# A change to a kernel

A Trainium2 kernel in raw Bass. Each change is traced through the code before it is run; then its result is given, and at the end why.

## The inputs

From the reference program:

~~~python
D_MODEL = 1024
BATCH = 1
SEQ = 256
DEPTH = 2
N_MIXERS = 4
N_MEM = 256
HEAD_DIM = 64
MEM_HEADS = 4
MEM_WIDTH = MEM_HEADS * HEAD_DIM
MLA_HEADS = 12
MLA_Q_LORA = 384
MLA_KV_LORA = 256
MLA_NOPE = 64
MLA_ROPE = 32
MLA_V = 64
ROPE_THETA = 10000.0
Q_BLOCK = 128
A_IN = MLA_Q_LORA + MLA_KV_LORA + MLA_ROPE + MEM_WIDTH
A_OUT = MLA_HEADS * MLA_V + MEM_WIDTH
DIL_GROUPS = ((128, 1), (512, 4), (2048, 16))
DIL_HEADS = 8
DIL_BLOCK = 64
DIL_QKV = len(DIL_GROUPS) * 3 * DIL_HEADS * HEAD_DIM
B_IN = DIL_QKV + MEM_WIDTH
B_OUT = DIL_HEADS * HEAD_DIM + MEM_WIDTH
ALIBI_MAX = 8.0
CONV_CH = 768
CONV_WIDTH = 31
C_IN = 2 * CONV_CH + MEM_WIDTH
C_OUT = CONV_CH + MEM_WIDTH
SC_CH = 768
SC_WIDTH = 3
D_IN = 3 * SC_CH + MEM_WIDTH
D_OUT = SC_CH + MEM_WIDTH
D_FF = 2816
EPS = 1e-6
NEG = -1e30
kernel_name = "hybrid_interleaved_mla_dilated_conformer_shortconv_encoder"
_drawn_inputs = setup_inputs
def setup_inputs(seed: int = 0) -> dict:
    key = jax.random.key(seed)
    ks = jax.random.split(key, 32)
    f32 = jnp.float32
    def w(k, shape, fan_in):
        return jax.random.normal(k, shape, f32) * fan_in ** -0.5
    def gain(k, shape):
        return 1.0 + 0.05 * jax.random.normal(k, shape, f32)
    na, nb_, nc, nd = _n_uses(0), _n_uses(1), _n_uses(2), _n_uses(3)
    offset = jax.random.randint(ks[2], (BATCH, 1), 0, 4096, dtype=jnp.int32)
    positions = offset + jnp.arange(SEQ, dtype=jnp.int32)[None, :]
    return {
        "x": jax.random.normal(ks[0], (BATCH, SEQ, D_MODEL), f32),
        "mem": jax.random.normal(ks[1], (BATCH, N_MEM, D_MODEL), f32),
        "positions": positions,
        "norm_g": gain(ks[3], (DEPTH, 7, D_MODEL)),
        "ffn_w_gate": w(ks[4], (DEPTH, 2, D_MODEL, D_FF), D_MODEL),
        "ffn_w_up": w(ks[5], (DEPTH, 2, D_MODEL, D_FF), D_MODEL),
        "ffn_w_down": w(ks[6], (DEPTH, 2, D_FF, D_MODEL), D_FF),
        "mem_w_kv": w(ks[7], (DEPTH, D_MODEL, 2 * MEM_WIDTH), D_MODEL),
        "a_w_in": w(ks[8], (na, D_MODEL, A_IN), D_MODEL),
        "a_q_norm": gain(ks[9], (na, MLA_Q_LORA)),
        "a_kv_norm": gain(ks[10], (na, MLA_KV_LORA)),
        "a_w_uq": w(ks[11], (na, MLA_Q_LORA, MLA_HEADS * (MLA_NOPE + MLA_ROPE)), MLA_Q_LORA),
        "a_w_ukv": w(ks[12], (na, MLA_KV_LORA, MLA_HEADS * (MLA_NOPE + MLA_V)), MLA_KV_LORA),
        "a_w_out": w(ks[13], (na, A_OUT, D_MODEL), A_OUT),
        "b_w_in": w(ks[14], (nb_, D_MODEL, B_IN), D_MODEL),
        "b_w_out": w(ks[15], (nb_, B_OUT, D_MODEL), B_OUT),
        "c_w_in": w(ks[16], (nc, D_MODEL, C_IN), D_MODEL),
        "c_conv_w": w(ks[17], (nc, CONV_WIDTH, CONV_CH), CONV_WIDTH),
        "c_conv_b": 0.02 * jax.random.normal(ks[18], (nc, CONV_CH), f32),
        "c_ln_g": gain(ks[19], (nc, CONV_CH)),
        "c_ln_b": 0.02 * jax.random.normal(ks[20], (nc, CONV_CH), f32),
        "c_w_out": w(ks[21], (nc, C_OUT, D_MODEL), C_OUT),
        "d_w_in": w(ks[22], (nd, D_MODEL, D_IN), D_MODEL),
        "d_conv_w": w(ks[23], (nd, SC_WIDTH, SC_CH), SC_WIDTH),
        "d_w_out": w(ks[24], (nd, D_OUT, D_MODEL), D_OUT),
    }
def setup_inputs(seed=0):
    import zlib
    import numpy as np
    out = dict(_drawn_inputs(seed))
    spreads = {}
    factors = {}
    for name, (base, spread) in spreads.items():
        noise = np.random.default_rng([zlib.crc32(name.encode()), seed]).standard_normal(out[name].shape)
        drawn = base * np.exp(spread * noise) if base else spread * noise
        out[name] = __import__('jax').numpy.asarray(drawn.astype(out[name].dtype))
    for name, factor in factors.items():
        out[name] = (out[name] * factor).astype(out[name].dtype)
    return out
~~~

## The kernel

This version passes the check below. Parts that the changes do not touch are left out, as marked.

~~~python
from contextlib import ExitStack
import numpy as np
import concourse.bass as bass
from concourse import mybir
F32 = mybir.dt.float32
F32R = mybir.dt.float32r
I32 = mybir.dt.int32
ALU = mybir.AluOpType
ACT = mybir.ActivationFunctionType
AX_X = mybir.AxisListType.X
P = 128
D = 1024
KT = D // P
SEQ = 256
NT = SEQ // P
NMEM = 256
# ... lines 17 to 19 left out
HD = 64
# ... lines 21 to 23 left out
QK = NOPE + ROPE
# ... lines 25 to 31 left out
RING = 3
LOOKAHEAD = 2
# ... lines 34 to 36 left out
FILLERS = (0, 2, 1, 1, 0, 0)
COUNTS = (FFN_PIECES, MIX0_PIECES, FFN_PIECES + 1, FFN_PIECES + 1, MIX1_PIECES, FFN_PIECES)
BASES = tuple(sum(COUNTS[:s]) for s in range(len(COUNTS)))
PIECES = sum(COUNTS)
FFNS = {0: 0, 2: 1, 3: 2, 5: 3}
# ... lines 42 to 47 stand in the diff
TP2 = float(np.float32(np.float64(2 * np.pi - TP1) // 2.0 ** -21 * 2.0 ** -21))
TP3 = float(2 * np.pi - TP1 - TP2)
ROUND = float(1.5 * 2 ** 23)
# ... lines 51 to 54 left out
          (0, 1, 0, 0), (1, 0, 1, 0), (0, 0, 1, 0), (0, 1, 0, 0), (0, 1, 0, 0), (0, 1, 0, 0),
          (0, 0, 1, 0), (0, 1, 0, 0), (0, 1, 0, 0), (0, 1, 0, 0), (0, 0, 0, 0), (0, 1, 1, 1)]
# ... lines 57 to 62 stand in the diff
G_KV = G_Q + QL // P
G_N = G_KV + KVL // P
def build(nc, x_in, mem_in, pos_in, stream, gcols, grows, consts, out):
    with ExitStack() as ctx:
# ... lines 67 to 74 left out
        work = sb("work", [P, NT, D])
        junk = sb("junk", [P, D])
        h_hi = sb("h_hi", [P, KT, SEQ], F32R)
        h_lo = sb("h_lo", [P, KT, SEQ], F32R)
        memT = sb("memT", [P, KT, NMEM])
        m_hi = sb("m_hi", [P, KT, NMEM], F32R)
        m_lo = sb("m_lo", [P, KT, NMEM], F32R)
        a_hi = sb("a_hi", [P, 4, SEQ], F32R)
        a_lo = sb("a_lo", [P, 4, SEQ], F32R)
        kmT = sb("kmT", [P, 2, NMEM])
        vm = sb("vm", [P, 2, MEM_HEADS * HD])
        qmT = sb("qmT", [P, 2, SEQ])
# ... lines 87 to 91 left out
        ang = sb("ang", [P, NT, 6, 16])
        cc = sb("cc", [P, NT, 32])
        ss = sb("ss", [P, NT, 32])
# ... lines 95 to 106 left out
        ps = ctx.enter_context(nc.psum_tensor("ps", [P, 8, 512], F32))
# ... lines 108 to 126 left out
        ident = cst[:, C_ID:C_ID + P]
# ... lines 128 to 132 left out
        ident_in, consts_in, gcol_in, mem_in_s, pos_s = (sem(n) for n in (
# ... lines 134 to 136 left out
        half_set, rope_step, rope_sin, rope_ready = (sem(n) for n in (
            "half_set", "rope_step", "rope_sin", "rope_ready"))
        ms_ready, ve_ready, rstd_ready = sem("ms_ready"), sem("ve_ready"), sem("rstd_ready")
        x_ready, xn_a, xn_d, xT_done, h_hi_ready, h_lo_ready = (sem(n) for n in (
            "x_ready", "xn_a", "xn_d", "xT_done", "h_hi_ready", "h_lo_ready"))
        y_done, yg_done = sem("y_done"), sem("yg_done")
        memn_ready, memT_done, memT_ready = sem("memn_ready"), sem("memT_done"), sem("memT_ready")
# ... lines 144 to 158 left out
        def gain(layer, r, kt):
            c = (layer * 7 + r) * KT + kt
            return gcol[:, c:c + 1]
# ... lines 162 to 169 left out
        for s in range(len(BASES)):
# ... lines 171 to 175 left out
            return rstd[:, k:k + 1], k + 1
        def parts_of(key):
            return 1 if key[0] in ("cq", "ckv") else 2
        def sums_before(k):
            return sum(parts_of(key) for key in SQUARES[:k])
        def y_of(s, t):
            return (y_done, s + 1) if t == 0 else (w_used, BASES[s] + COUNTS[s])
        def up_of(c):
            return (up_done, c // 2 + 1) if c % 2 == 0 else (w_used, BASES[1] + 7 + c // 2)
        def chunk(c):
# ... lines 186 to 194 left out
        def evacuated(k):
            count = sum(2 if STEPS1[i][0] == "qk" else 1 for i in range(k % 2, k + 1, 2))
            return (z1_a, z1_d)[k % 2], count
# ... lines 198 to 200 left out
        def _(sp):
            for t in range(NT):
                sp.dma_start(x[:, t, :], x_in[t]).then_inc(x_in_s[t], 16)
            sp.dma_start(cst[:, 0:P], consts[:, 0:P]).then_inc(ident_in, 16)
            sp.dma_start(gcol[:, :], gcols).then_inc(gcol_in, 16)
# ... lines 206 to 213 left out
            sp.wait_ge(xT_done, NT * KT // 2)
            for t in range(NT):
                sp.dma_start(work[:, t, :], mem_in[t]).then_inc(mem_in_s, 16)
            for s, base in enumerate(BASES):
                a = base + 6
                start = RING if s == 0 else BASES[s - 1] + 6
# ... lines 220 to 235 left out
            for t in range(NT):
                for b in range(2):
                    cols = slice(b * D // 2, (b + 1) * D // 2)
                    sp.wait_ge(x_ready, 2 * (NT * (len(BASES) - 1) + t) + b + 1)
                    sp.dma_start(out[t][:, cols], x[:, t, cols]).then_inc(out_done, 16)
            sp.wait_ge(out_done, 16 * NT * 2)
        @block.gpsimd
        def _(pool):
# ... lines 244 to 246 left out
            def link(ins):
                steps[0] += 1
                ins.then_inc(rope_step, 1)
                pool.wait_ge(rope_step, steps[0])
            def rotary_angles():
# ... lines 252 to 273 left out
                pool.wait_ge(rope_sin, 2)
                pool.tensor_copy(cc[:, :, 16:32], cc[:, :, 0:16]).then_inc(rope_ready, 1)
                pool.tensor_scalar(ss[:, :, 0:16], ss[:, :, 16:32], -1.0, None, ALU.mult).then_inc(rope_ready, 1)
# ... lines 277 to 298 left out
        def _(act):
            def mean_square(key, src, scale, half=0):
# ... lines 301 to 305 left out
                act.activation(junk[:, c:c + src.shape[-1]], src, ACT.Square, scale=scale,
                               accum_out=stat_ms[:, k, half:half + 1]).then_inc(ms_ready, 1)
            def normalise(s, t):
                r, ready = root_of(("x", s, t))
                act.wait_ge(rstd_ready, ready)
                act.activation(work[:, t, 0:D // 2], x[:, t, 0:D // 2], ACT.Copy, scale=r).then_inc(xn_a, 1)
            def split(n, slot, count, half=None):
                if half != 1:
                    act.wait_ge(w_landed[slot], 16 * count)
                    if not isinstance(n, int) or n >= RING:
                        act.wait_ge(w_used, n - (RING - 1))
                c = slice(0, PIECE) if half is None else slice(half * PIECE // 2, (half + 1) * PIECE // 2)
                act.activation(w_hi[:, slot, c], raw[:, slot, c],
                               ACT.Copy).then_inc(hi_ready, 2 if half is None else 1)
            def ahead(n, half=None):
                n += LOOKAHEAD
                if n < PIECES:
                    split(n, n % RING, n // RING + 1, half)
            def mean_square_x(s, t):
                for b in range(2):
                    if s == 0:
                        act.wait_ge(x_in_s[t], 16)
# ... lines 328 to 339 stand in the diff
                for t in range(NT):
                    act.wait_ge(*y_of(s, t))
                    for b in range(2):
                        if b:
# ... lines 344 to 358 stand in the diff
                    act.wait_ge(a_done, F - 1)
                act.activation(silu_g[:, f % 2, :], ps[:, GU_BANK[s] + f % 2, 0:SEQ], ACT.Silu).then_inc(silu_done, 1)
            def act_hi(F, f, slot, used):
                act.wait_ge(a_done, F + 1)
# ... lines 363 to 375 stand in the diff
                act.wait_ge(memT_ready, KT // 2)
                for kt in range(KT):
                    act.activation(m_hi[:, kt, :], memT[:, kt, :], ACT.Copy,
                                   scale=gain(layer, 6, kt)).then_inc(m_hi_ready, 1)
            def ffn(s):
                base, F0 = BASES[s] + FILLERS[s], FT * FFNS[s]
# ... lines 382 to 396 stand in the diff
                    r = (base - 1 + LOOKAHEAD) % RING
                    q = (base - 1 + LOOKAHEAD) // RING
                    act_hi(F - 1, 1, 1, None)
                    split(n + 2, r, c + q + 1)
                    silu(s, F, 0)
                    split(n + 3, (r + 1) % RING, c + q + 1 + (r + 1) // RING)
                    act_hi(F, 0, 0, n + 2)
# ... lines 404 to 409 stand in the diff
                n = base + 3 * last - 1
                act_hi(F0 + FT - 3, 1, 1, None)
                ahead(n)
                silu(s, F0 + FT - 2, 0)
                act_hi(F0 + FT - 2, 0, 2, None)
                ahead(n + 1)
                silu(s, F0 + FT - 1, 1)
                act_hi(F0 + FT - 1, 1, 3, None)
                ahead(n + 2)
                post_norm(s)
            unit = [0]
            def tick(s, count=1):
                u0, units = UNITS[s]
                for i in range(unit[0], unit[0] + count):
                    if 2 <= i < len(units) + 2:
                        kind, h, t = units[i - 2]
                        u = u0 + i - 2
                        n = 512 if kind == "dil" else SEQ
# ... lines 428 to 430 left out
                        act.activation(probT[:, i % 2, 0:n], ps[:, PT_BANK, 0:n],
                                       ACT.Copy).then_inc(pT_ready, 1)
                    if i < len(units):
                        kind, h, t = units[i]
                        u = u0 + i
                        n = 512 if kind == "dil" else SEQ
# ... lines 437 to 439 left out
                        src = sbias[:, i % 2, :] if kind == "dil" else ps[:, S_BANK + i % 2, 0:SEQ]
                        act.activation(prob[:, i % 2, 0:n], src, ACT.Exp, bias=neg_max[:, u:u + 1],
                                       accum_out=den[:, u:u + 1]).then_inc(p_done, 1)
                unit[0] += count
            def beside(s, n, ticks):
                ahead(n, 0)
                tick(s, ticks[0])
                ahead(n, 1)
                tick(s, sum(ticks[1:]))
            def out_hi(s, g):
# ... lines 450 to 452 left out
                act.activation(dst, ps[:, PT_BANK, :], ACT.Copy).then_inc(oh_hi, 1)
# ... lines 454 to 458 left out
            def mem_keys(s):
                act.wait_ge(w_used, BASES[s] + 1)
                act.activation(kmT[:, :, :].rearrange("p a b -> p (a b)"), ps[:, Y_BANK[s - 1], :],
                               ACT.Copy).then_inc(km_ready, 1)
            def mixer0():
# ... lines 464 to 472 left out
                act.activation(qmT[:, :, :].rearrange("p a b -> p (a b)"), ps[:, 4, :], ACT.Copy,
                               scale=HD ** -0.5).then_inc(qm_ready, 1)
                act.wait_ge(latT_done, 1)
                for c in range(5):
                    g = gcol[:, (G_Q + c):(G_Q + c + 1)]
                    act.activation(m_hi[:, c, :], ps[:, 5 + c // 2, c % 2 * SEQ:(c % 2 + 1) * SEQ], ACT.Copy,
                                   scale=g).then_inc(lat_hi, 1)
                def take(c):
# ... lines 481 to 486 left out
                    act.activation(tok[:, c % 4, :, 0:own].rearrange("p (b h) n -> p b h n", b=2),
                                   src[:, :, :, 0:own], ACT.Copy).then_inc(tok_a, 1)
                def turned(c):
# ... lines 490 to 492 left out
                    act.activation(dst.rearrange("p (b h) n -> p b h n", b=2),
                                   ps[0:QK, 2 * t:2 * t + 2, 0:3 * P].rearrange("p b (h n) -> p b h n", h=3),
                                   ACT.Copy, scale=QK ** -0.5 if is_q else 1.0).then_inc(tokT_a, 1)
                tick(s)
                for piece, ticks in enumerate(TICKS0):
# ... lines 498 to 507 left out
                mem_gain(1)
                out_his(s, base + 10, TICKS0_OUT)
                post_norm(s)
            def mixer1():
                s, base = 4, BASES[4]
                ahead(base)
                act.wait_ge(w_used, base + 1)
                act.activation(qmT[:, :, :].rearrange("p a b -> p (a b)"), ps[:, 0, :], ACT.Copy,
                               scale=HD ** -0.5).then_inc(qm_ready, 1)
                for j, (kind, g, p) in enumerate(STEPS1):
# ... lines 518 to 524 left out
                    if j % 2 == 0:
                        act.wait_ge(w_used, n + 1)
                        if kind == "qk":
                            act.activation(q1T[:, g, p, :], ps[:, b, 0:SEQ], ACT.Copy,
                                           scale=HD ** -0.5).then_inc(z1_a, 1)
                            act.activation(k1T[:, g, p, :], ps[:, b, SEQ:2 * SEQ], ACT.Copy).then_inc(z1_a, 1)
                        else:
                            dst, src = value_rows(kind, p, b)
                            act.activation(dst, src, ACT.Copy).then_inc(z1_a, 1)
                out_his(s, base + 19, TICKS1_OUT)
                post_norm(s)
# ... lines 536 to 550 stand in the diff
                elif s == 4:
                    mixer1()
                else:
                    ffn(s)
        @block.vector
        def _(dve):
            def split(n, slot, half=None):
                dve.wait_ge(hi_ready, 2 * n + (1 if half == 0 else 2))
                c = slice(0, PIECE) if half is None else slice(half * PIECE // 2, (half + 1) * PIECE // 2)
                dve.tensor_tensor(w_lo[:, slot, c], raw[:, slot, c], w_hi[:, slot, c].bitcast(F32),
                                  ALU.subtract).then_inc(lo_ready, 2 if half is None else 1)
            def ahead(n, half=None):
                n += LOOKAHEAD
                if n < PIECES:
                    split(n, n % RING, half)
            def normalise(s, t):
# ... lines 567 to 580 stand in the diff
                for t in range(NT):
                    r, ready = root_of(("y", s, t))
                    squared = sums_before(ready - 1)
                    dve.wait_ge(g_row_in, 16 * (s + 1))
                    for b in (1, 0):
                        half = slice(b * D // 2, (b + 1) * D // 2)
# ... lines 587 to 590 left out
                        dve.tensor_tensor(work[:, t, half], ps[:, Y_BANK[s] + 2 * t + b, :], g_row[:, half],
                                          ALU.mult).then_inc(yg_done, 1)
                    if s < 5 and t == NT - 1:
                        normalise(s + 1, 0)
                    dve.wait_ge(yg_done, 2 * (NT * s + t + 1))
                    dve.wait_ge(rstd_ready, ready)
                    for b in range(2):
                        half = slice(b * D // 2, (b + 1) * D // 2)
# ... lines 599 to 607 stand in the diff
                if not isinstance(F, int) or F >= 2:
                    dve.wait_ge(a_hi_ready, F - 1)
                dve.tensor_tensor(act_f[:, f % 2, :], silu_g[:, f % 2, :], ps[:, GU_BANK[s] + 2 + f % 2, 0:SEQ],
                                  ALU.mult).then_inc(a_done, 1)
            def act_lo(F, f, slot):
                dve.wait_ge(a_hi_ready, F + 1)
                dve.tensor_tensor(a_lo[:, slot, :], act_f[:, f % 2, :], a_hi[:, slot, :].bitcast(F32),
                                  ALU.subtract).then_inc(a_lo_ready, 1)
            def mem_norm():
                for t in range(NT):
                    r, ready = root_of(("mem", 0, t))
                    dve.wait_ge(rstd_ready, ready)
                    dve.tensor_scalar(work[:, t, :], work[:, t, :], r, None,
                                      ALU.mult).then_inc(memn_ready, 1)
            def mem_gain(layer):
                for kt in range(KT):
                    dve.wait_ge(m_hi_ready, KT * layer + kt + 1)
                    dve.scalar_tensor_tensor(m_lo[:, kt, :], memT[:, kt, :], gain(layer, 6, kt),
                                             m_hi[:, kt, :].bitcast(F32), ALU.mult,
                                             ALU.subtract).then_inc(m_lo_ready, 1)
            def ffn(s):
                base, F0 = BASES[s] + FILLERS[s], FT * FFNS[s]
                ahead(base)
                act_mul(s, F0, 0, base)
                if s == 0:
                    mem_norm()
# ... lines 634 to 641 stand in the diff
                    r = (base - 1 + LOOKAHEAD) % RING
                    act_lo(F - 1, 1, 1)
                    split(n + 2, r)
                    act_mul(s, F, 0, n)
                    split(n + 3, (r + 1) % RING)
                    act_lo(F, 0, 0)
# ... lines 648 to 653 stand in the diff
                n = base + 3 * last - 1
                act_lo(F0 + FT - 3, 1, 1)
                ahead(n)
                act_mul(s, F0 + FT - 2, 0, n)
                act_lo(F0 + FT - 2, 0, 2)
                ahead(n + 1)
                act_mul(s, F0 + FT - 1, 1, n + 1)
                act_lo(F0 + FT - 1, 1, 3)
                ahead(n + 2)
                post_norm(s)
            def mem_values(s):
                n, b = (BASES[1] + 2, 1) if s == 1 else (BASES[3] + 1, Y_BANK[2])
# ... lines 666 to 668 left out
            def tick(s, count=1):
                u0, units = UNITS[s]
                for i in range(unit[0], unit[0] + count):
                    if i < len(units):
# ... lines 673 to 675 left out
                        src = ps[:, S_BANK + i % 2, 0:SEQ]
                        if kind == "dil":
                            if i >= 2:
                                dve.wait_ge(p_done, u - 1)
                            dve.scalar_tensor_tensor(sbias[:, i % 2, :], dist[:, t, :], -(ALIBI_STEP ** (h + 1)),
                                                     ps[:, S_BANK + i % 2, :], ALU.mult, ALU.add).then_inc(sb_done, 1)
# ... lines 682 to 685 left out
                    if 3 <= i < len(units) + 3:
# ... lines 687 to 691 left out
                        dve.tensor_scalar(work[:, t, c:c + HD], ps[:, O_BANK, 0:HD], rden[:, u:u + 1], None,
                                          ALU.mult).then_inc(o_ready, 1)
# ... lines 694 to 704 left out
            def out_lo(s, g):
# ... lines 706 to 709 left out
                dve.tensor_tensor(lo, ps[:, PT_BANK, :], hi.bitcast(F32), ALU.subtract).then_inc(oh_lo, 1)
# ... lines 711 to 715 left out
            def rotate(dst, src, temp, cos, sin, done, temps):
                lo, hi = slice(0, 16), slice(16, 32)
                dve.tensor_tensor(temp[0], src, cos, ALU.mult).then_inc(temps, 1)
                dve.tensor_tensor(temp[1][:, :, lo], src[:, :, hi], sin[:, :, lo], ALU.mult).then_inc(temps, 1)
                dve.tensor_tensor(temp[1][:, :, hi], src[:, :, lo], sin[:, :, hi], ALU.mult).then_inc(temps, 1)
# ... lines 721 to 724 left out
            def mixer0():
# ... lines 726 to 730 left out
                for t in range(NT):
                    for kind, a, n, bank in (("cq", 0, QL, 2), ("ckv", QL, KVL, 0)):
                        r, ready = root_of((kind, 1, t))
                        dve.wait_ge(rstd_ready, ready)
                        dve.tensor_scalar(zc[:, t, a:a + n], ps[:, bank + t, 0:n], r, None,
                                          ALU.mult).then_inc(lat_ready, 1)
# ... lines 737 to 740 left out
                for c in range(5):
                    dve.wait_ge(lat_hi, min(c // 2 * 2 + 2, 5))
                    dve.scalar_tensor_tensor(m_lo[:, c, :], ps[:, 5 + c // 2, c % 2 * SEQ:(c % 2 + 1) * SEQ],
                                             gcol[:, G_Q + c:G_Q + c + 1], m_hi[:, c, :].bitcast(F32), ALU.mult,
                                             ALU.subtract).then_inc(lat_lo, 1)
# ... lines 746 to 759 left out
                def turned(c):
# ... lines 761 to 763 left out
                    dve.tensor_scalar(dst.rearrange("p (b h) n -> p b h n", b=2),
                                      ps[0:QK, 2 * t:2 * t + 2, 0:3 * P].rearrange("p b (h n) -> p b h n", h=3),
                                      QK ** -0.5 if is_q else 1.0, None, ALU.mult).then_inc(tokT_d, 1)
                tick(s)
                for piece, ticks in enumerate(TICKS0):
# ... lines 769 to 777 left out
                mem_gain(1)
                out_los(s, base + 10, TICKS0_OUT)
                post_norm(s)
            def mixer1():
                s, base = 4, BASES[4]
                ahead(base)
                for j, (kind, g, p) in enumerate(STEPS1):
# ... lines 785 to 791 left out
                    if j % 2 == 1:
                        dve.wait_ge(w_used, n + 1)
                        if kind == "qk":
                            dve.tensor_scalar(q1T[:, g, p, :], ps[:, b, 0:SEQ], HD ** -0.5, None,
                                              ALU.mult).then_inc(z1_d, 1)
                            dve.tensor_copy(k1T[:, g, p, :], ps[:, b, SEQ:2 * SEQ]).then_inc(z1_d, 1)
                        else:
                            dst, src = value_rows(kind, p, b)
                            dve.tensor_copy(dst, src).then_inc(z1_d, 1)
                out_los(s, base + 19, TICKS1_OUT)
# ... lines 802 to 815 stand in the diff
                elif s == 4:
                    mixer1()
# ... lines 818 to 820 left out
        def _(pe):
            def arrived(n):
                pe.wait_ge(lo_ready, 2 * n + 2)
            def triple(out_ap, st_hi, st_lo, mv_hi, mv_lo, start, stop):
                pe.matmul(out_ap, st_hi, mv_hi, start=start, stop=False)
                pe.matmul(out_ap, st_hi, mv_lo, start=False, stop=False)
# ... lines 827 to 844 stand in the diff
                    pe.wait_ge(a_done, F - 1)
                for half in range(2):
                    wh, wl = (w[:, slot, half * 1024:(half + 1) * 1024].rearrange("p (k n) -> p k n", k=KT)
# ... lines 848 to 854 stand in the diff
            def quarter(s, slot, src_hi, src_lo, row, j, t, first, last):
                sh, sl = src_hi[:, row, t * P:(t + 1) * P], src_lo[:, row, t * P:(t + 1) * P]
                for k, (st, w) in enumerate(((sh, w_hi), (sh, w_lo), (sl, w_hi))):
                    for half in range(2):
                        c = j * 1024 + half * 512
                        ins = pe.matmul(ps[:, Y_BANK[s] + 2 * t + half, :], st, w[:, slot, c:c + 512],
                                        start=first and k == 0, stop=last and k == 2)
                return ins
            def mem_transposes():
                pe.wait_ge(memn_ready, NT)
                for kt in range(KT):
                    for t in range(NT):
                        c = kt % 2 * NMEM + t * P
                        last = pe.transpose(ps[:, kt // 2, c:c + P], work[:, t, kt * P:(kt + 1) * P], ident)
                last.then_inc(memT_done, 1)
# ... lines 870 to 882 stand in the diff
                    r = (base - 1) % RING
                    gate_up(s, F, 0, n, r)
# ... lines 885 to 912 left out
            def columns(slot, out_ap, src_hi, src_lo):
                wh, wl = weights(slot)
                for m in range(2):
                    for kt in range(KT):
                        last = triple(out_ap[:, m * SEQ:(m + 1) * SEQ], wh[:, kt, m * P:(m + 1) * P],
                                      wl[:, kt, m * P:(m + 1) * P], src_hi[:, kt, :], src_lo[:, kt, :],
                                      kt == 0, kt == KT - 1)
                        if kt == KT // 2 - 1:
                            yield
                    if m == 1:
                        last.then_inc(w_used, 1)
                    yield
            def rows(slot, outs, width, src_hi, src_lo):
                wh, wl = weights(slot)
                for t in range(NT):
                    for kt in range(KT):
                        last = triple(outs[t], src_hi[:, kt, t * P:(t + 1) * P], src_lo[:, kt, t * P:(t + 1) * P],
                                      wh[:, kt, 0:width], wl[:, kt, 0:width], kt == 0, kt == KT - 1)
                        if kt == KT // 2 - 1:
                            yield
                    if t == NT - 1:
                        last.then_inc(w_used, 1)
                    yield
# ... lines 936 to 952 stand in the diff
                u0, units = UNITS[s]
                for i in range(unit[0], unit[0] + count):
                    if i < len(units):
                        kind, h, t = units[i]
                        tok_cols = slice(t * P, (t + 1) * P)
# ... lines 958 to 960 left out
                        if kind == "mla":
# ... lines 962 to 964 left out
                            last = pe.matmul(bank[:, 0:SEQ], qT[0:QK, h, tok_cols], kT[0:QK, h, :],
                                             start=True, stop=True)
                        else:
                            pr = slice(h % 2 * HD, (h % 2 + 1) * HD)
                            if kind == "mem":
                                last = pe.matmul(bank[:, 0:SEQ], qmT[pr, h // 2, tok_cols], kmT[pr, h // 2, :],
                                                 start=True, stop=True)
                            else:
# ... lines 973 to 975 left out
                                pe.matmul(bank[:, 0:SEQ], q1T[pr, 0, h // 2, tok_cols], k1T[pr, 0, h // 2, :],
                                          start=True, stop=True)
                                for g in (1, 2):
                                    last = pe.matmul(bank[:, SEQ + (g - 1) * P:SEQ + g * P],
# ... lines 980 to 982 left out
                    if 2 <= i < len(units) + 2:
# ... lines 984 to 988 left out
                        for c in range(4 if kind == "dil" else 2):
                            last = pe.transpose(ps[:, PT_BANK, c * P:(c + 1) * P],
                                                prob[:, j % 2, c * P:(c + 1) * P], ident)
                        last.then_inc(pT_done, 1)
                        pt_free[0] = (pT_ready, u0 + j + 1)
                    if 3 <= i < len(units) + 3:
# ... lines 995 to 1005 left out
                        elif kind == "mla":
# ... lines 1007 to 1009 left out
                        for c, v in enumerate(vals):
# ... lines 1011 to 1013 left out
                unit[0] += count
            def turn_out(s, g):
# ... lines 1016 to 1018 left out
                for k in range(2):
                    for t in range(NT):
                        c = k * SEQ + t * P
                        last = pe.transpose(ps[:, PT_BANK, c:c + P],
                                            work[:, t, (k0 + k) * P:(k0 + k + 1) * P], ident)
                last.then_inc(oT_done, 1)
                pt_free[0] = (oh_lo, g + 1 + (4 if s == 4 else 0))
            def project(s, n0, ticks):
                groups = len(ticks)
                src_hi, src_lo = (h_hi, h_lo) if s == 1 else (m_hi, m_lo)
                for g in range(groups):
                    arrived(n0 + g)
                    pe.wait_ge(oh_lo, g + 1 + (4 if s == 4 else 0))
                    for q in range(4):
# ... lines 1033 to 1038 left out
                            last.then_inc(w_used, 1)
                        tick(s, ticks[g][q])
                        if q == 2 and g < groups - 1:
# ... lines 1042 to 1048 stand in the diff
                run(rows((base + 3) % RING, [ps[:, 2 + t, 256:256 + P + ROPE] for t in range(NT)], P + ROPE,
                         h_hi, h_lo))
# ... lines 1051 to 1053 left out
                run(rows((base + 4) % RING, [ps[:, t, 0:256] for t in range(NT)], 256, h_hi, h_lo))
                arrived(base + 5)
                run(columns((base + 5) % RING, ps[:, 4, :], h_hi, h_lo))
                for t in range(NT):
                    pe.wait_ge(lat_ready, 2 * t + 2)
                    for c in range(5):
                        last = pe.transpose(ps[:, 5 + c // 2, c % 2 * SEQ + t * P:c % 2 * SEQ + (t + 1) * P],
                                            zc[:, t, c * P:(c + 1) * P], ident)
# ... lines 1062 to 1066 left out
                def turn(c):
# ... lines 1068 to 1072 left out
                    for h in range(6):
                        last = pe.transpose(ps[0:QK, 2 * t + h // 3, h % 3 * P:(h % 3 + 1) * P],
                                            tok[:, c % 4, h, :], ident)
                    last.then_inc(tokT_done, 1)
                for piece in range(4):
                    n = base + 6 + piece
                    arrived(n)
                    kts, k0, width = (3, 0, 3 * QK) if piece % 2 == 0 else (2, 3, 3 * 2 * HD)
                    for t in range(NT):
# ... lines 1082 to 1086 left out
                        for b in range(2):
                            if t or b:
                                tick(s, TICKS0[piece][2 * t + b - 1])
                            for k in range(kts):
                                o = k * 2 * width + b * width
                                last = triple(ps[:, 2 * t + b, 0:width], m_hi[:, k0 + k, t * P:(t + 1) * P],
                                              m_lo[:, k0 + k, t * P:(t + 1) * P], w_hi[:, n % RING, o:o + width],
                                              w_lo[:, n % RING, o:o + width], k == 0, k == kts - 1)
# ... lines 1095 to 1100 left out
                        turn_out(s, 0)
                    tick(s, TICKS0[piece][5])
# ... lines 1103 to 1109 stand in the diff
                    n, b = base + 1 + k, (1 + k) % 4
                    arrived(n)
# ... lines 1112 to 1117 left out
                    if kind == "qk":
                        product = columns(n % RING, ps[:, b, :], h_hi, h_lo)
                    else:
                        product = rows(n % RING, [ps[:, b, t * 256:(t + 1) * 256] for t in range(NT)], 256,
                                       h_hi, h_lo)
                    for q, _ in enumerate(product):
# ... lines 1124 to 1129 left out
            for s in range(6):
                unit[0] = 0
                if s in (1, 2):
# ... lines 1133 to 1139 stand in the diff
                elif s == 4:
                    mixer1()
                else:
                    ffn(s)
ROPE_STEPS = 1 + NT + 5 + 12 + 1 + 4
def _token_order():
    return np.arange(SEQ).reshape(SEQ // CLASSES, CLASSES).T.reshape(-1)
def _constants():
# ... lines 1148 to 1150 left out
    for g, (window, dil) in enumerate(GROUPS):
# ... lines 1152 to 1154 left out
    rows = []
    for t in range(NT):
        own = slice(t * P, (t + 1) * P)
        assert all((table[g][own, :P * NT].min(1) < MASKED).all() for g in range(3))
        rows.append(np.concatenate([table[0][own, :], table[1][own, own], table[2][own, own]], axis=1))
    dist = np.stack(rows, 1).reshape(P, -1)
    inv = np.float32(10000.0) ** (-np.arange(16, dtype=np.float32) / np.float32(16))
    return np.concatenate([np.eye(P), dist, np.broadcast_to(inv, (P, 16))], axis=1).astype(np.float32)
def _by_columns(w, cols):
    w = w[:, cols]
# ... lines 1165 to 1172 left out
def _stream(a):
    pieces = []
    def ffn(l, i):
        wg, wu, wd = a["ffn_w_gate"][l, i], a["ffn_w_up"][l, i], a["ffn_w_down"][l, i]
        def gate_up(f):
            cols = slice(f * P, (f + 1) * P)
# ... lines 1179 to 1194 left out
        for kt in (n, *range(0, n, 2)):
# ... lines 1196 to 1217 left out
    def cols(g, which, p, pairs=1):
# ... lines 1219 to 1258 left out
~~~

## The check

Each version is built for the chip and then run in the instruction-level simulator with its race detector on. The run must end, and the outputs must be finite and agree with the reference within bounds. A version can fail by a data race, a semaphore race, a deadlock, NaN or inf, wrong values, a read of memory that it has not written, or a refusal by the build. The simulator fills memory that was never written with NaN and refuses most reads of bytes that still belong to an earlier tile. The race detector takes semaphore waits and drains, with what follows from them, as order. Queue order serves between TensorE's matmuls and transposes, except in the row-tile case below; on another engine it does not order a compute instruction's write after an earlier compute instruction's read, whatever the distance. It also counts as data races, when nothing orders them, two engines on one PSUM bank and 32-partition quadrant, reads included; two matmuls from different row tiles of one tiling mode into one bank and quadrant; and two Pool instructions in which different Q7 cores both read or both write the same 16 partitions, the cores being counted from each operand's start partition. A wait on an engine's compute instruction covers its earlier compute instructions. Most reads of SBUF or PSUM bytes last written under another tensor's name are refused, padding included.

## Change 1, to the kernel above

~~~diff
--- before.py
+++ after.py
@@ -42,6 +42,7 @@
 Y_BANK = (0, 0, 4, 0, 0, 4)
 X_BANK = (0, 4, 4, 0, 4, 4)
 GU_BANK = {0: 4, 2: 0, 3: 4, 5: 0}
+EARLY = (True, False, True, True, True, True)
 S_BANK, PT_BANK, O_BANK = 4, 6, 7
 HALF_PI = float(np.pi / 2)
 TP1 = float(np.float32(6.28125))
@@ -57,6 +58,7 @@
 TICKS1_OUT = [(1, 1, 1, 1), (0, 0, 0, 0), (0, 0, 0, 0)]
 TICKS0 = [(1, 1, 1, 1, 0, 0), (1, 0, 1, 0, 1, 0), (0, 1, 1, 1, 1, 2), (1, 1, 1, 1, 1, 1)]
 TICKS0_OUT = [(1, 1, 1, 1), (1, 1, 1, 2), (2, 2, 2, 0), (0, 0, 0, 0)]
+FRONT, BACK = range(KT // 2), range(KT // 2, KT)
 C_ID, C_DIST, C_INV = 0, P, P + 2 * 512
 C_N = C_INV + 16
 G_Q = 2 * 7 * KT
@@ -328,12 +330,11 @@
                     else:
                         act.wait_ge(x_ready, 2 * (NT * (s - 1) + t) + b + 1)
                     mean_square(("x", s, t), x[:, t, b * D // 2:(b + 1) * D // 2], 1.0 / 32, b)
-            def pre_norm(s):
-                if s == 0:
-                    act.wait_ge(gcol_in, 16)
-                for kt in range(KT):
-                    act.wait_ge(xT_done, KT // 2 * (NT * s + 1) + kt // 2 + 1)
-                    act.activation(h_hi[:, kt, :], ps[:, X_BANK[s] + kt // 2, kt % 2 * SEQ:(kt % 2 + 1) * SEQ],
+            def pre_norm(s, t, kts=range(KT)):
+                for kt in kts:
+                    act.wait_ge(xT_done, KT // 2 * (NT * s + (t if EARLY[s] else NT - 1)) + kt // 2 + 1)
+                    c = kt % 2 * SEQ + t * P
+                    act.activation(h_hi[:, kt, t * P:(t + 1) * P], ps[:, X_BANK[s] + kt // 2, c:c + P],
                                    ACT.Copy, scale=gain(s // 3, 2 * (s % 3), kt)).then_inc(h_hi_ready, 1)
             def post_norm(s):
                 last = BASES[s] + COUNTS[s] - 1
@@ -344,15 +345,26 @@
                             act.wait_ge(yg_done, 2 * (NT * s + t) + 1)
                         mean_square(("y", s, t), ps[:, Y_BANK[s] + 2 * t + b, :],
                                     (2.0 if s in FFNS else 1.0) / 32, b)
+                    if s == 5:
+                        continue
+                    early = EARLY[s + 1]
                     if t == NT - 1:
-                        if s < 5:
-                            normalise(s + 1, 0)
-                        ahead(last, 0)
-                    if s < 5:
-                        mean_square_x(s + 1, t)
-                if s < 5:
-                    ahead(last, 1)
-                    normalise(s + 1, NT - 1)
+                        normalise(s + 1, 0)
+                        if not early or FILLERS[s + 1]:
+                            ahead(last, 0)
+                        if early:
+                            pre_norm(s + 1, 0, FRONT)
+                    mean_square_x(s + 1, t)
+                    if t == NT - 1:
+                        if early:
+                            pre_norm(s + 1, 0, BACK)
+                        else:
+                            ahead(last, 1)
+                        normalise(s + 1, t)
+                        if not early:
+                            pre_norm(s + 1, 0)
+                        elif FILLERS[s + 1]:
+                            ahead(last, 1)
             def silu(s, F, f):
                 act.wait_ge(g_done, F + 1)
                 if not isinstance(F, int) or F >= 2:
@@ -363,13 +375,14 @@
                 if used is not None:
                     act.wait_ge(w_used, used)
                 act.activation(a_hi[:, slot, :], act_f[:, f % 2, :], ACT.Copy).then_inc(a_hi_ready, 1)
-            def mem_norm():
+            def mem_squares():
                 act.wait_ge(mem_in_s, 16 * NT)
                 for t in range(NT):
                     for b in range(2):
                         mean_square(("mem", 0, t), work[:, t, b * D // 2:(b + 1) * D // 2], 1.0 / 32, b)
+            def mem_turned():
+                act.wait_ge(memT_done, 1)
                 for b in range(KT // 2):
-                    act.wait_ge(memT_done, 1)
                     act.activation(memT[:, 2 * b:2 * b + 2, :].rearrange("p a b -> p (a b)"), ps[:, b, :],
                                    ACT.Copy).then_inc(memT_ready, 1)
             def mem_gain(layer):
@@ -382,15 +395,12 @@
                 ahead(base)
                 silu(s, F0, 0)
                 if s == 0:
-                    mem_norm()
+                    mem_squares()
                 act_hi(F0, 0, 0, None)
                 ahead(base + 1)
                 silu(s, F0 + 1, 1)
                 if s == 0:
-                    mem_gain(0)
-                    act.wait_ge(rope_step, ROPE_STEPS)
-                    act.activation(ss[:, :, 16:32], ang[:, :, 0, :], ACT.Sin).then_inc(rope_sin, 1)
-                    act.activation(cc[:, :, 0:16], ang[:, :, 5, :], ACT.Sin).then_inc(rope_sin, 1)
+                    mem_turned()
                 def period(c):
                     n = base + 3 * c - 1
                     F = F0 + 2 * c
@@ -404,6 +414,11 @@
                     split(n + 4, (r + 2) % RING, c + q + 1 + (r + 2) // RING)
                     silu(s, F + 1, 1)
                 period(1)
+                if s == 0:
+                    mem_gain(0)
+                    act.wait_ge(rope_step, ROPE_STEPS)
+                    act.activation(ss[:, :, 16:32], ang[:, :, 0, :], ACT.Sin).then_inc(rope_sin, 1)
+                    act.activation(cc[:, :, 0:16], ang[:, :, 5, :], ACT.Sin).then_inc(rope_sin, 1)
                 last = FT // 2 - 1
                 with act.Fori(2, last) as c:
                     period(c)
@@ -536,15 +551,19 @@
             for t in range(NT):
                 mean_square_x(0, t)
                 normalise(0, t)
-            for n in range(LOOKAHEAD):
-                split(n, n, 1)
+            act.wait_ge(gcol_in, 16)
+            pre_norm(0, 0)
+            split(0, 0, 1)
             for s in range(6):
-                if FILLERS[s] and s != 3:
+                if FILLERS[s]:
                     ahead(BASES[s])
-                    mem_keys(s)
-                elif s == 3:
-                    ahead(BASES[s])
-                pre_norm(s)
+                    if s != 3:
+                        mem_keys(s)
+                pre_norm(s, NT - 1)
+                if s == 0:
+                    split(1, 1, 1)
+                elif EARLY[s] and not FILLERS[s]:
+                    ahead(BASES[s] - 1)
                 unit[0] = 0
                 if s == 1:
                     mixer0()
@@ -567,14 +586,13 @@
                 r, ready = root_of(("x", s, t))
                 dve.wait_ge(rstd_ready, ready)
                 dve.tensor_scalar(work[:, t, D // 2:], x[:, t, D // 2:], r, None, ALU.mult).then_inc(xn_d, 1)
-            def pre_norm(s):
-                if s == 0:
-                    dve.wait_ge(gcol_in, 16)
-                for kt in range(KT):
-                    dve.wait_ge(h_hi_ready, KT * s + kt // 2 * 2 + 2)
-                    dve.scalar_tensor_tensor(h_lo[:, kt, :],
-                                             ps[:, X_BANK[s] + kt // 2, kt % 2 * SEQ:(kt % 2 + 1) * SEQ],
-                                             gain(s // 3, 2 * (s % 3), kt), h_hi[:, kt, :].bitcast(F32),
+            def pre_norm(s, t, kts=range(KT)):
+                for kt in kts:
+                    dve.wait_ge(h_hi_ready, KT * (NT * s + t) + kt // 2 * 2 + 2)
+                    c = kt % 2 * SEQ + t * P
+                    cols = slice(t * P, (t + 1) * P)
+                    dve.scalar_tensor_tensor(h_lo[:, kt, cols], ps[:, X_BANK[s] + kt // 2, c:c + P],
+                                             gain(s // 3, 2 * (s % 3), kt), h_hi[:, kt, cols].bitcast(F32),
                                              ALU.mult, ALU.subtract).then_inc(h_lo_ready, 1)
             def post_norm(s):
                 last = BASES[s] + COUNTS[s] - 1
@@ -599,9 +617,18 @@
                         dve.scalar_tensor_tensor(x[:, t, half], work[:, t, half], r,
                                                  x[:, t, half], ALU.mult, ALU.add).then_inc(x_ready, 1)
                 if s < 5:
-                    ahead(last, 0)
+                    early = EARLY[s + 1]
+                    if not early or FILLERS[s + 1]:
+                        ahead(last, 0)
+                    if early:
+                        pre_norm(s + 1, 0, FRONT)
                     normalise(s + 1, NT - 1)
-                    ahead(last, 1)
+                    if early:
+                        pre_norm(s + 1, 0, BACK)
+                    if not early or FILLERS[s + 1]:
+                        ahead(last, 1)
+                    if not early:
+                        pre_norm(s + 1, 0)
             def act_mul(s, F, f, n):
                 dve.wait_ge(silu_done, F + 1)
                 dve.wait_ge(w_used, n + 1)
@@ -634,8 +661,6 @@
                 act_lo(F0, 0, 0)
                 ahead(base + 1)
                 act_mul(s, F0 + 1, 1, base + 1)
-                if s == 0:
-                    mem_gain(0)
                 def period(c):
                     n = base + 3 * c - 1
                     F = F0 + 2 * c
@@ -648,6 +673,8 @@
                     split(n + 4, (r + 2) % RING)
                     act_mul(s, F + 1, 1, n + 2)
                 period(1)
+                if s == 0:
+                    mem_gain(0)
                 last = FT // 2 - 1
                 with dve.Fori(2, last) as c:
                     period(c)
@@ -802,14 +829,19 @@
                 post_norm(s)
             for t in range(NT):
                 normalise(0, t)
-            for n in range(LOOKAHEAD):
-                split(n, n)
+            dve.wait_ge(gcol_in, 16)
+            pre_norm(0, 0)
+            split(0, 0)
             for s in range(6):
                 if FILLERS[s]:
                     ahead(BASES[s])
                     if s == 3:
                         mem_values(s)
-                pre_norm(s)
+                pre_norm(s, NT - 1)
+                if s == 0:
+                    split(1, 1)
+                elif EARLY[s] and not FILLERS[s]:
+                    ahead(BASES[s] - 1)
                 unit[0] = 0
                 if s == 1:
                     mixer0()
@@ -827,18 +859,18 @@
                 return pe.matmul(out_ap, st_lo, mv_hi, start=False, stop=stop)
             def weights(slot):
                 return (w[:, slot, :].rearrange("p (k n) -> p k n", k=KT) for w in (w_hi, w_lo))
-            def pre_norm(s):
-                if s == 0:
-                    pe.wait_ge(ident_in, 16)
-                for t in range(NT):
-                    for kt in range(KT):
-                        if kt % (KT // 2) == 0:
-                            pe.wait_ge((xn_a, xn_d)[kt // (KT // 2)], NT * s + t + 1)
-                        c = kt % 2 * SEQ + t * P
-                        last = pe.transpose(ps[:, X_BANK[s] + kt // 2, c:c + P],
-                                            work[:, t, kt * P:(kt + 1) * P], ident)
-                        if kt % 2:
-                            last.then_inc(xT_done, 1)
+            def pre_norm(s, t):
+                for kt in range(KT):
+                    if kt % (KT // 2) == 0:
+                        pe.wait_ge((xn_a, xn_d)[kt // (KT // 2)], NT * s + t + 1)
+                    if kt % 2 == 0 and t:
+                        if EARLY[s]:
+                            pe.wait_ge(h_lo_ready, KT * NT * s + kt + 2)
+                    c = kt % 2 * SEQ + t * P
+                    last = pe.transpose(ps[:, X_BANK[s] + kt // 2, c:c + P],
+                                        work[:, t, kt * P:(kt + 1) * P], ident)
+                    if kt % 2:
+                        last.then_inc(xT_done, 1)
             def gate_up(s, F, f, n, slot, first=False):
                 arrived(n)
                 if not isinstance(F, int) or F >= 2:
@@ -848,7 +880,7 @@
                               for w in (w_hi, w_lo))
                     for kt in range(KT):
                         if first and half == 0:
-                            pe.wait_ge(h_lo_ready, KT * s + kt + 1)
+                            pe.wait_ge(h_lo_ready, KT * (NT * s + 1) + kt + 1)
                         last = triple(ps[:, GU_BANK[s] + 2 * half + f % 2, 0:SEQ], wh[:, kt, :], wl[:, kt, :],
                                       h_hi[:, kt, :], h_lo[:, kt, :], kt == 0, kt == KT - 1)
                     last.then_inc((g_done, w_used)[half], 1)
@@ -870,13 +902,13 @@
             def ffn(s):
                 base, F0 = BASES[s] + FILLERS[s], FT * FFNS[s]
                 gate_up(s, F0, 0, base, base % RING, first=True)
-                if s == 0:
-                    mem_transposes()
                 if s == 2:
                     pe.wait_ge(km_ready, 2)
                 if s == 3:
                     pe.wait_ge(vm_ready, 2)
                 gate_up(s, F0 + 1, 1, base + 1, (base + 1) % RING)
+                if s == 0:
+                    mem_transposes()
                 def period(c, first=False):
                     n = base + 3 * c - 1
                     F = F0 + 2 * c
@@ -936,17 +968,25 @@
             def run(product):
                 for _ in product:
                     pass
+            def filler(s, product):
+                for q, _ in enumerate(product):
+                    if q == 1 and EARLY[s]:
+                        pre_norm(s, 0)
             def memory_keys(s):
                 arrived(BASES[s])
                 pe.wait_ge(m_lo_ready, KT * (2 if s > 1 else 1))
                 pe.wait_ge(yg_done, 2 * NT * (s - 1) + 2)
-                run(columns(BASES[s] % RING, ps[:, Y_BANK[s - 1], :], m_hi, m_lo))
+                filler(s, columns(BASES[s] % RING, ps[:, Y_BANK[s - 1], :], m_hi, m_lo))
             def memory_values(s):
                 n, b = (BASES[1] + 1, 1) if s == 1 else (BASES[3], Y_BANK[2])
                 arrived(n)
                 if s == 3:
                     pe.wait_ge(yg_done, 2 * NT * (s - 1) + 2)
-                run(rows(n % RING, [ps[:, b, t * 256:(t + 1) * 256] for t in range(2)], 256, m_hi, m_lo))
+                product = rows(n % RING, [ps[:, b, t * 256:(t + 1) * 256] for t in range(2)], 256, m_hi, m_lo)
+                if s == 3:
+                    filler(s, product)
+                else:
+                    run(product)
             unit = [0]
             pt_free = [None]
             def tick(s, count=1):
@@ -1042,7 +1082,7 @@
                             turn_out(s, g + 1)
             def mixer0():
                 s, base = 1, BASES[1]
-                pe.wait_ge(h_lo_ready, KT * (s + 1))
+                pe.wait_ge(h_lo_ready, KT * NT * (s + 1))
                 arrived(base + 2)
                 run(rows((base + 2) % RING, [ps[:, 2 + t, 0:256] for t in range(NT)], 256, h_hi, h_lo))
                 arrived(base + 3)
@@ -1103,7 +1143,7 @@
                 project(s, base + 10, TICKS0_OUT)
             def mixer1():
                 s, base = 4, BASES[4]
-                pe.wait_ge(h_lo_ready, KT * (s + 1))
+                pe.wait_ge(h_lo_ready, KT * NT * (s + 1))
                 arrived(base)
                 run(columns(base % RING, ps[:, 0, :], h_hi, h_lo))
                 for k, (kind, g, p) in enumerate(STEPS1):
@@ -1133,7 +1173,11 @@
                     memory_keys(s)
                 if s == 3:
                     memory_values(s)
-                pre_norm(s)
+                if s == 0:
+                    pe.wait_ge(ident_in, 16)
+                if not (FILLERS[s] and EARLY[s]):
+                    pre_norm(s, 0)
+                pre_norm(s, NT - 1)
                 if s == 1:
                     memory_values(s)
                     mixer0()
~~~

### Trace

1. Hunks in order.
- `EARLY`: false only for s=1. `FRONT`, `BACK`: kt 0-3 and 4-7.
- ACT `pre_norm(s, t, kts)`: per tile; reads `ps` bank `X_BANK[s] + kt // 2`, writes 128 columns of `h_hi`; `h_hi_ready` now 16 per s.
- ACT `post_norm`: `pre_norm(s+1, 0)` moved in; `ahead(last, ·)` made conditional.
- `mem_norm` split into `mem_squares` and `mem_turned` (banks 0-3); `mem_gain(0)` and both Sin moved after `period(1)`.
- ACT main: `pre_norm(0, 0)`, splits reordered, `ahead(BASES[s] - 1)` for s=5.
- DVE: same restructuring; `h_lo_ready` 16 per s.
- PE `pre_norm(s, t)` with a new `h_lo_ready` wait; `gate_up` and mixer waits rescaled; `mem_transposes` after the second `gate_up`; `filler` places `pre_norm(s, 0)` inside the memory product.

2. Counts. `xT_done` gains 4 per tile, 8 per s, as before. `FILLERS` = (0,2,1,1,0,0): s=2,3 get tile 0 through `filler` (q==1 occurs once, in `columns` and in `rows`); s=0,1,4,5 through `if not (FILLERS[s] and EARLY[s])`. Each tile is transposed once. ACT, s=2, t=0, kt=0 waits 4·4+1=17, the first increment of s=2; t=1, kt=7 waits 24. DVE at s=0, t=1, kt=0 waits `h_hi_ready` 8+2=10, ACT's kt=1 of tile 1. `gate_up` at s=0 waits 9..16; mixer0 waits 32; mixer1 80. All reachable and exact.

3. Bank sharing inside pre_norm. The Trainium skill, PSUM — Partial Sum Buffer, states that any two engines on one bank and quadrant collide, even at disjoint columns. Tile 1 transposes into the banks that tile 0 is read from. Early s=0, kt=2: `pe.wait_ge(h_lo_ready, KT * NT * s + kt + 2)` = 4, DVE's kt=3 of tile 0, which followed `h_hi_ready` 4; bank 1 is free of both readers. ACT's tile 1 reads wait 5..8. For s=1, ACT waits 4·3+kt//2+1 = 13..16, after tile 1's transposes. ACT against DVE at s=1: ACT tile 1 comes after `mem_keys(1)`, DVE tile 0 waits only `h_hi_ready` 18..24. Does ACT's read of bank 4 (`X_BANK[1]`) in `pre_norm(1, 1)` follow DVE's read in `pre_norm(1, 0)`?

4. ACT between the two: `ahead(BASES[1])`, then `mem_keys(1)`. Split n = B1+2 waits `w_used` ≥ B1; `mem_keys` waits B1+1, which is `memory_keys(1)`'s increment. PE order at s=1: `memory_keys(1)`, `pre_norm(1,0)`, `pre_norm(1,1)`, `memory_values(1)`. `memory_keys(1)` needs `arrived(B1)`, `lo_ready` ≥ 2·B1+2: piece B1, split at `ahead(B1-2)`, the `ahead(n + 2)` before DVE's `post_norm(0)` or earlier. Its other waits: `m_lo_ready` 8 and `yg_done` 2, both earlier on DVE. ACT's `xT_done` 13..16 derive from nothing on DVE later than `xn_d` 4, DVE's `normalise(1, 1)`, which precedes `ahead(last, 1)` and `pre_norm(1, 0)`.

5. Which piece is `ahead(last, ·)`: last = B1-1, n = B1+1. ACT's split of B1+2 writes `w_hi` slot (B1+2)%3, waiting `w_landed` and `w_used` ≥ B1 (piece B1-1 consumed). Could `w_landed` carry an order from DVE? The SP lines that reload `raw` are left out. The load of piece B1+2 reuses the slot of piece B1-1, which needs at most DVE's split of B1-1; that split lies well before DVE's `pre_norm(1, 0)`. Any SP wait on a later DVE event existed in the passing code, where DVE's next increments after `ahead(last, 1)` came from `ahead(BASES[1])`, which itself waits for ACT's split of B1+2 and so cannot gate its load. The rescaled `h_lo_ready` has no SP hunk. No printed wait on ACT lies downstream of DVE's `h_lo_ready` 17..24.

6. Follow it. ACT finishes `pre_norm(1, 0)` (`h_hi_ready` 24), splits B1+2, copies `kmT`, then reads `ps[:, 4, 128:256]` with `xT_done` ≥ 13 already met. DVE reads `ps[:, 4, 0:128]` and `ps[:, 4, 256:384]` after `h_hi_ready` 18, with nothing making ACT wait for it. Both span 128 partitions of bank 4; the same holds for banks 5-7. In the early case the PE wait of step 3 supplies this order through `xT_done`; `if EARLY[s]` removes it for s=1. Two engines, one bank and quadrant, no semaphore chain: a data race. In time, the long split on ACT probably lets DVE finish first, yet the detector counts only waits and drains here.

7. Earlier places, s=0. Start: ACT `pre_norm(0,0)` needs `xn_d` 1; DVE runs both `normalise` first, needing `rstd_ready` for tile 1 from ACT's squares, issued before. No cycle. ACT `split(0,0,1)` then `pre_norm(0,1)` needs `h_lo_ready` 2..8, all before DVE's `split(0, 0)`. SP's `wait_ge(xT_done, NT * KT // 2)` = 8 still means both tiles transposed before `work` is overwritten.

8. `mem_transposes` writes banks 0-3 after `gate_up` waits reached `h_lo_ready` 16, so the X readers are done. It needs `memn_ready` 2 from DVE after `act_mul(F0)`; the squares come from ACT after the first silu. `mem_turned` reads banks 0-3, which the down projection writes (`Y_BANK[0]` = 0). ACT's `act_hi(F - 1, ...)` in `period(1)` follows `mem_turned`, and a completed later ACT instruction covers it, but the first down matmul for F0 needs only `a_lo` of F0, produced before. The PE lines of `period(c, first)` are left out; the old code also had these copies, there before `act_hi(F0)`. In `period(1)` PE's `gate_up(F0+2)` waits `a_done` F0+1, from `act_mul(F0)`, before `mem_turned`; `arrived(base+2)` comes from `ahead(base)`, also earlier; `ahead(base + 1)` precedes it too. Whether a `memT_ready` wait or the `a_lo_ready` for F0+1 guards the first down matmul cannot be seen. Undecided; if open it is also a race.

9. `mem_gain(0)` later: `m_lo_ready` is first needed in `memory_keys(1)`, far after. Pool waits `rope_sin` 2 before its later work; those lines are partly left out. PE's progress through `period(1)` could depend on Pool's `rstd` only for norms already served, so no cycle shows.

10. Later s. s=2: filler bank `Y_BANK[1]`=0, X banks 4-7, disjoint; s=3: filler bank 4, X banks 0-3. s=4,5: X banks 4-7 against Y banks 0-3. s=5 defers `ahead(B5-1)`, piece B5+1, to after `pre_norm(5,1)`; s=4 has `FILLERS` 0 and early, so `ahead(B4-1)` is likewise deferred; `hi_ready` order stays by piece. ACT `pre_norm(s+1,0,FRONT)` follows its own `normalise(s+1,0)`; DVE's is issued before tile 1's `yg_done` wait. For s=2 PE reaches tile 0 after `arrived(B2)`, split earlier. No deadlock appears. PE writes to X banks after attention use in s=4→5 are covered by `xn_a`, `xn_d`.

11. Weighing. Counts agree, operands are legal (float32r writes as before, PSUM read by ACT and DVE only). The unordered ACT and DVE reads of banks 4-7 at s=1 follow from printed lines on every schedule, unless a left-out SP wait closes them. The open question of step 8 would fail the same way, earlier. Forecast: a data race, PSUM bank conflict.

Verdict before the run: it fails with a data race (chance of passing: 17 in 100).

### Result

The version failed with a data race.

~~~text
PsumBankConflict: PSUM bank conflict (core 0): Activation READ(ps) and the earlier DVE READ(ps) both use PSUM bank 4, partitions 0-31, and nothing orders them: the earlier instruction is DVE instruction #120 and engine Activation is only synchronized with DVE instructions through #117.
Prior Instruction I-2122 : DVE TensorScalarPtr wait:S[h_hi_ready]>=18 out=[dt.float32r@h_lo_set+256:[[2048, 128], [1, 128]]] in=[dt.float32@ps_set+2304:[[4096, 128], [1, 128]], dt.float32@gcol_set+17:[[117, 128], [1, 1]], dt.float32@h_hi_set+256:[[2048, 128], [1, 128]]] op0=AluOpType.mult reverse0=False op1=AluOpType.subtract reverse1=False apply_transpose=False is_tensor_scalar_addr=False is_scalar_tensor_tensor=True is_tensor_tensor_scan=False negate_second_output=False  update:S[h_lo_ready]++1
Current Instruction I-773 : ACT Activation wait:S[xT_done]>=13 out=[dt.float32r@h_hi_set+128:[[2048, 128], [1, 128]]] in=[dt.float32@ps_set+2176:[[4096, 128], [1, 128]], 0, dt.float32@gcol_set+16:[[117, 128], [1, 1]], 0] func=ActivationFunctionType.Copy  update:S[h_hi_ready]++1
~~~

## Trying a fix

Step 6 found it: I-773, ACT's `pre_norm(1, 1)` with `xT_done` 13, and I-2122, DVE's `pre_norm(1, 0)` with `h_hi_ready` 18, share bank 4. ACT needs `h_lo_ready` per bank; removing PE's `if EARLY[s]` instead would deadlock against ACT's tile 0 wait.

~~~diff
--- before.py
+++ after.py
@@ -334,4 +334,6 @@
                 for kt in kts:
                     act.wait_ge(xT_done, KT // 2 * (NT * s + (t if EARLY[s] else NT - 1)) + kt // 2 + 1)
+                    if t and not EARLY[s]:
+                        act.wait_ge(h_lo_ready, KT * NT * s + kt // 2 * 2 + 2)
                     c = kt % 2 * SEQ + t * P
                     act.activation(h_hi[:, kt, t * P:(t + 1) * P], ps[:, X_BANK[s] + kt // 2, c:c + P],
~~~

At s=1 ACT's tile 1 waits 18, 20, 22 and 24, so both DVE reads of each bank come first. DVE's tile 0 needs only `h_hi_ready` up to 24 and splits that ACT issued earlier, so no cycle forms. The early stages keep PE's wait. Step 8 likely holds, since the reported conflict comes later in the program; a fault in stages 2 to 5 is the remaining risk. Chance of passing: 85 in 100.

The patched version passed the check.

The run confirms that ordering ACT's tile 1 reads at s=1 after DVE's tile 0 reads, bank by bank, closes the fault; the patched version was not run on a chip. The patch cures it and keeps the per-tile passes. It gives up the freedom of ACT's second pass to overlap or overtake DVE's first in the same bank. The run bears out "Step 8 likely holds", which rested on left-out PE lines.

## Why change 1 failed

The deciding rule is the message's own: two engines that use one PSUM bank and quadrant need an order, reads included.

Before the change ACT read each bank in a single pass per stage. DVE's wait `KT * s + kt // 2 * 2 + 2` came after both ACT reads of the bank, and ACT did not return to it within `pre_norm`.

On a chip, overlapping reads would raise status 1004 and mostly return wrong data; whether they overlap in time is not run.

The trace in hindsight. Step 6 decided it, with the branch that step 3 had pointed to. Step 1's "`ahead(BASES[s] - 1)` for s=5" omitted s=4, which step 10 supplied. Step 5 rested on left-out SP lines; the message shows they give no order past DVE #117. Step 8's doubt over `mem_turned` rested on left-out PE lines; the patched version leaves `mem_turned` and `mem_transposes` unchanged and passes, so the checker finds them ordered. Step 6's remark that DVE probably finishes first was a guess; the message names the DVE read of bank 4 as the earlier one, but gives no times. Step 9's Pool reasoning rested partly on left-out lines; the pass shows no cycle there.

To carry over. When the accesses to a PSUM bank are split into more passes, check that every two accesses by different engines to one bank and 32-partition quadrant, reads included, are ordered one way or the other; here that pair was the first engine's second pass and the other engine's first pass. Check it for each value of a per-stage flag, since the ordering wait may exist in only one branch.
